# A change to a kernel

A Trainium2 kernel in raw Bass. Each change is traced through the code before it is run; then its result is given, and at the end why.

## The inputs

From the reference program:

~~~python
D_MODEL = 1024
BATCH = 1
SEQ = 512
DEPTH = 2
HEAD_DIM = 64
PLE_DIM = 256
GRID_W = 64
ROPE_THETA = 10000.0
RMS_EPS = 1e-6
D_FF = 2816
A_HEADS = 12
A_KV_HEADS = 4
A_GROUP = A_HEADS // A_KV_HEADS
A_RADIUS = 128
B_PAIRS = ((128, 1), (512, 4), (2048, 16))
B_SLOTS = 4
B_HEADS = B_SLOTS * len(B_PAIRS)
C_HEADS = D_MODEL // HEAD_DIM
NA_KH = 8
NA_KW = 16
A_Q = A_HEADS * HEAD_DIM
A_KV = A_KV_HEADS * HEAD_DIM
B_W = B_HEADS * HEAD_DIM
AB_IN = A_Q + 2 * A_KV + 3 * B_W
AB_OUT = A_Q + B_SLOTS * HEAD_DIM
C_IN = 3 * C_HEADS * HEAD_DIM
C_OUT = C_HEADS * HEAD_DIM
N_EVEN = (DEPTH + 1) // 2
N_ODD = DEPTH // 2
NEG_INF = -1e30
DEPTH_2 = 1
EPS = 1e-6
D_MIX = D_MODEL
HG_HEADS = 4
HG_DK = 128
HG_DV = 128
HG_WIDTH = HG_HEADS * HG_DV
HG_CHUNK = 64
NSA_HEADS = 8
NSA_KV_GROUPS = 2
NSA_HD = 64
NSA_WIDTH = NSA_HEADS * NSA_HD
NSA_KV = NSA_KV_GROUPS * NSA_HD
CMP_BLOCK = 32
CMP_STRIDE = 16
CMP_HIDDEN = 256
SEL_BLOCK = 64
N_SEL = 16
WINDOW = 512
Q_BLOCK = 128
TOP_K = 8
def setup_inputs(seed=0):
    out = dict(first_inputs(seed))
    for name, value in second_inputs(seed + 1).items():
        if name != "x":
            out[name + "_2"] = value
    return out
def setup_inputs(seed=0):
    import zlib
    import numpy as np
    out = dict(_drawn_inputs(seed))
    spreads = {}
    factors = {'sink_a': 56.32,
     'norm1_g_2': 2.969,
     'hg_norm_g_2': 16.467,
     'cmp_pos_k_2': 8.0,
     'cmp_b1_k_2': 60.97,
     'cmp_pos_v_2': 14.085,
     'cmp_b1_v_2': 64.0,
     'final_g_2': 7.93,
     'norm2_g_2': 4.7,
     'router_bias_2': 3.366}
    for name, (base, spread) in spreads.items():
        noise = np.random.default_rng([zlib.crc32(name.encode()), seed]).standard_normal(out[name].shape)
        drawn = base * np.exp(spread * noise) if base else spread * noise
        out[name] = __import__('jax').numpy.asarray(drawn.astype(out[name].dtype))
    for name, factor in factors.items():
        out[name] = (out[name] * factor).astype(out[name].dtype)
    return out
~~~

## The kernel

This version passes the check below. Parts that the changes do not touch are left out, as marked.

~~~python
from contextlib import ExitStack, contextmanager
import numpy as np
import concourse.bass as bass
from concourse import mybir
ALU = mybir.AluOpType
ACT = mybir.ActivationFunctionType
AX = mybir.AxisListType
F32 = mybir.dt.float32
F32R = mybir.dt.float32r
I32 = mybir.dt.int32
P = 128
T = 512
TT = T // P
D = 1024
KD = D // P
# ... lines 16 to 22 left out
N_EXP = 64
EXP_H = 256
TOP_K = 8
MAX_BLOCKS = T * TOP_K // P + N_EXP
# ... lines 27 to 68 left out
        self.eng, self.sem, self.n, self.turn = eng, sem, 0, None
# ... lines 70 to 85 left out
def block_kernel(nc, dr, out, stop_at=None):
    with ExitStack() as ctx:
        def sb(name, n):
            return ctx.enter_context(nc.sbuf_tensor(name, [P, n], F32))
        def sem(name):
            return ctx.enter_context(nc.semaphore(name))
# ... lines 92 to 102 left out
        big = sb("big", 16384)
# ... lines 104 to 106 left out
        mask = sb("mask", 3072)
# ... lines 108 to 113 left out
        std = sb("std", T)
# ... lines 115 to 117 left out
        small = sb("small", 512)
        cols = sb("cols", NCOL)
        mod = sb("mod", 64)
        ps_t = ctx.enter_context(nc.psum_tensor("ps", [P, 8 * T], F32))
# ... lines 122 to 126 left out
        sq, sil, tmp = tiles(sq_buf[:, :], T), tiles(sil_buf[:, :], T), tiles(tmp_buf[:, :], T)
        ps = tiles(ps_t[:, :], T)
# ... lines 129 to 268 left out
        mx = small[:, 0:8]
        negm = small[:, 8:16]
        den = small[:, 16:24]
        es = small[:, 24:26]
        fac = small[:, 32:40]
        rden = small[:, 40:48]
        p_in, p_upper, p_parted = sem("p_in"), sem("p_upper"), sem("p_parted")
        hg = {n: sem(f"hg_{n}") for n in ("mask_in", "sig", "ln_in", "ln", "diff", "e", "ql", "kl", "qk", "mul", "pv",
                                          "ex", "kx", "x_ps", "x_sb", "o_sq", "o_sum", "o_std", "o_out", "lbe")}
        cm = {n: sem(f"cm_{n}") for n in ("blk", "g1", "th", "hid", "kv")}
        rt = {n: sem(f"rt_{n}") for n in ("lg", "sig")}
        moe = {n: sem(f"moe_{n}") for n in ("sil", "hid", "dn", "sh")}
        tab = {n: sem(f"tab_{n}") for n in (
            "const_in",
# ... lines 283 to 288 left out
            "in",
            "blocks", "blocks_out", "row_in", "ready")}
        gathered = [sem(f"gathered{s}") for s in range(2)]
        raw_in = [[sem(f"raw_in{s}{j}") for j in range(3)] for s in range(2)]
# ... lines 293 to 309 stand in the diff
        raw_hi = [hid_buf[:, 2 * j * RAW:(2 * j + 1) * RAW] for j in range(3)]
        raw_lo = [hid_buf[:, (2 * j + 1) * RAW:(2 * j + 2) * RAW] for j in range(3)]
        xg = [sq_buf[:, :], tmp_buf[:, :]]
        xgt_hi, xgt_lo = ([tiles(b[:, s * D:(s + 1) * D], P) for s in range(2)] for b in (w_hi_buf, w_lo_buf))
        o_sb = [stage_buf[:, s * D:(s + 1) * D] for s in range(2)]
        ht_at = 16384 + NS * SCMAX
        hid_t_hi, hid_t_lo = ([tiles(hid_buf[:, ht_at + (2 * j + s) * EXP_H:ht_at + (2 * j + s + 1) * EXP_H], P)
                               for s in range(2)] for j in range(2))
        tok = big[:, 12288:16384].rearrange("p (t n) -> p t n", n=D)
# ... lines 319 to 337 stand in the diff
        def u(phase):
            return BASE[phase][0]
        hg_e = [tmp[:, 0, :], tmp[:, 1, :], s_buf[:, 5 * T:6 * T], s_buf[:, 6 * T:7 * T]]
        hg_kl, hg_ql = ([s_buf[:, (j + s) * T:(j + s + 1) * T] for s in range(2)] for j in (0, 2))
        hg_masked = [tiles(b[:, 4 * T:5 * T], P) for b in (s_buf, pt_buf)]
        X_PAIRS = [(a, b) for a in range(TT) for b in range(a + 1, TT)]
        STAGES = ["ffn1_0", "mix_0", "ffn2_0", "ple_0", "ffn1_1", "mix_1", "ffn2_1", "ple_1", "mix_2", "moe"]
# ... lines 345 to 369 left out
        def _(sp):
            for s in range(2):
                c = slice(s * KD // 2 * T, (s + 1) * KD // 2 * T)
                sp.dma_start(h_buf[:, c], dr["xT"][:, c]).then_inc(x_in[s], 16)
            def load(phase, turn, s):
                sp.dma_start(stage[s], dr[phase][bass.ds(2 * turn + s, 1), :, :].rearrange("a p n -> p (a n)")
# ... lines 376 to 397 left out
            def load_ada(m, first):
                if not first:
                    sp.wait_ge(ada["used"], m + 1 - ADA_S)
                sp.dma_start(ada_w[m % ADA_S], dr["ada"][m, :, :]).then_inc(ada_in[m % ADA_S], 16)
# ... lines 402 to 409 left out
            def att_mask(name, ap, n, after=None):
                if after is not None:
                    sp.wait_ge(*after)
                sp.dma_start(mask[:, 0:n], dr[ap]).then_inc(ATT[name]["mask_in"], 16)
            for st in STAGES:
# ... lines 415 to 418 left out
                elif st.startswith("ple"):
                    l = st[-1]
                    sp.wait_ge(h_ready, NORM_H[f"ple_{l}"])
                    sp.dma_start(p_buf, dr["pT"][int(l), :, :]).then_inc(p_in, 16)
# ... lines 423 to 433 left out
                elif st == "mix_1":
# ... lines 435 to 439 left out
                    for hd in range(16):
# ... lines 441 to 443 left out
                        for r in range(2):
                            sp.dma_start(mask[64 * r:64 * r + 64, b + 64 * r:b + 64 * r + 960],
                                         dr["rpb"][hd, :, :]).then_inc(c_bias_in[hd % 2], 16)
                        load_ada(ADA_UNITS[st][hd], False)
                    others("out_c")
                elif st == "mix_2":
# ... lines 450 to 452 left out
                    sp.dma_start(mask[:, 0:1024], dr["mask_h"]).then_inc(hg["mask_in"], 16)
                    stream("cmp")
                    att_mask("n", "mask_n", 641, (hg["o_out"], 4))
                    stream("out_2")
# ... lines 457 to 463 stand in the diff
                    sp.wait_ge(tab["blocks"], 1)
                    sp.dma_start(dr["block_e"].rearrange("a p -> p a"), block_e).then_inc(tab["blocks_out"], 16)
                    sp.wait_ge(tab["blocks_out"], 16)
                    sp.dma_start(block_row, dr["block_e"]).then_inc(tab["row_in"], 16)
                    sp.wait_ge(tab["row_in"], 16)
                    turns = sp.value_load(n_turns[0:1, 0:1], min_val=1, max_val=MAX_BLOCKS // 2)
                    def expert_of(b):
                        return sp.value_load(block_row[0:1, b], min_val=0, max_val=N_EXP - 1)
                    def load_raw(e, s, j):
                        src = dr["exp_dn" if j == 2 else "exp_gu"][bass.ds(e, 1), :, :].rearrange("a p n -> p (a n)")
# ... lines 474 to 480 left out
                    sp.wait_ge(moe["dn"], KD)
# ... lines 482 to 484 left out
                    for s in range(2):
                        e = expert_of(slice(s + 2, s + 3))
                        for j in range(2):
                            sp.wait_ge(raw_parted[j], s + 1)
                            load_raw(e, s, j)
                    with sp.Fori(0, turns) as i:
                        for s in range(2):
                            e = expert_of(bass.ds(i * 2 + (s + 2), 1))
                            sp.wait_ge(raw_parted[2], i * 2 + (s + 1))
                            load_raw(e, s, 2)
# ... lines 495 to 506 stand in the diff
                sp.wait_ge(out_done, 16 * TT)
            else:
                sp.wait_ge(h_ready, H_AT[stop_at])
# ... lines 510 to 512 left out
        def _(pe):
# ... lines 514 to 525 left out
            def norm_sum(name):
                if name in TILEWISE:
                    for k in range(KD):
                        pe.wait_ge(sq_ready, TILE_N[name] + k + 1)
                        nc.tensor.matmul(ps[:, SUM_BANK[name], :], ones[:, :], sq[:, k % 2, :], start=(k == 0), stop=(k == KD - 1)
# ... lines 531 to 634 left out
            def hgrn():
                q, kk = tiles(big[:, R_HQ:R_HF], T), tiles(big[:, R_HF:R_HG], T)
                v = tiles(big[:, R_VI:R_VSW], T)
                def values(i):
                    hd, lv = i // 8, i % 8
                    pe.wait_ge(hg["mul"], i + 1)
                    if lv == 0 and hd >= 2:
                        pe.wait_ge(hg["o_out"], hd - 1)
# ... lines 643 to 647 left out
                for i in range(33):
# ... lines 649 to 676 left out
                    if (lv == 2 and i > 8) or i == 32:
                        pe.wait_ge(hg["o_sq"], i // 8)
                        nc.tensor.matmul(ps[:, 6, :], ones[:, :], sq[:, 0, :], start=True, stop=True).then_inc(hg["o_sum"], 1)
# ... lines 680 to 742 left out
            def ranks():
                pe.wait_ge(tab["sel"], 1)
                pe.wait_ge(tab["const_in"], 16)
# ... lines 746 to 754 left out
            def fill_table():
                hb = tiles(s_buf[:, 1536:2560], T)
                for n in range(TT * TOP_K):
                    pe.wait_ge(tab["pairs"], n + 1)
                    nc.tensor.matmul(ps[:, 6, 0:2 * BLOCKS], at_r[n % 4], at_b[n % 4], start=(n == 0),
                                     stop=(n == TT * TOP_K - 1)).then_inc(tab["filled"], 1)
                    if n % 4 == 3:
                        shared_dn(n // 4, hb)
            def shared_dn(m, hb):
                j, t = m // TT, m % TT
                if m == 0:
                    pe.wait_ge(moe["hid"], 1)
                if t == 0:
                    pe.wait_ge(loaded[j], 16 * ((u("shared") + 4 + j) // 2 + 1))
                if m >= 4:
                    pe.wait_ge(moe["sh"], m - 3)
# ... lines 771 to 773 left out
                last.then_inc(moe["dn"], 1)
            def turn_tokens(s, n, landed):
                pe.wait_ge(gathered[s], landed)
                if n is not None:
                    pe.wait_ge(bk["xt"], n)
                for k in range(KD):
                    last = nc.tensor.transpose(ps[:, k // 4, (k % 4) * P:(k % 4) * P + P], xg[s][:, k * P:k * P + P], eye[:, :])
                last.then_inc(bk["tx"], 1)
            def gate_up(s, n):
                pe.wait_ge(bk["xt"], n + 1)
                for j in range(2):
                    pe.wait_ge(raw_parted[j], n + 1)
# ... lines 786 to 790 left out
                    last.then_inc(bk["gua" if j == 0 else "gu"], 1)
            def turn_hidden(s, n):
                pe.wait_ge(bk["hid"], n + 1)
                for j in range(2):
                    last = nc.tensor.transpose(ps[:, 3, j * P:j * P + P], hid_b[s][:, j * P:j * P + P], eye[:, :])
                last.then_inc(bk["ht"], 1)
            def routed():
                pe.wait_ge(tab["ready"], 1)
                turns_n = pe.value_load(n_turns[0:1, 0:1], min_val=1, max_val=MAX_BLOCKS // 2)
                pe.sem_inc(bk["dn"], 1)
                pe.sem_inc(bk["oev"], 2)
# ... lines 802 to 805 left out
                with pe.Fori(0, turns_n) as i:
                    for s in range(2):
                        turn_tokens(s, i * 2 + (s + 2), i * 16 + 32)
                        gate_up(1 - s, i * 2 + (s + 1))
                        pe.wait_ge(bk["hts"], i * 2 + (s + 1))
                        pe.wait_ge(raw_parted[2], i * 2 + (s + 1))
                        pe.wait_ge(bk["oev"], i * 2 + (s + 1))
# ... lines 813 to 818 left out
                        last.then_inc(bk["dn"], 1)
# ... lines 820 to 828 left out
            for st in STAGES:
# ... lines 830 to 873 left out
                elif st == "moe":
# ... lines 875 to 884 left out
                    pe.wait_ge(moe["sh"], KD)
                    routed()
        @block.scalar
        def _(act):
            link = Chain(act, act_own)
            act.dma_start(cols[:, :], dr["cols"]).then_inc(consts_in, 16)
            act.dma_start(rot[:, :], dr["rot"]).then_inc(consts_in, 16)
            act.dma_start(eye[:, :], dr["eye"]).then_inc(consts_in, 16)
# ... lines 893 to 902 left out
            def squares(name, ready, n):
                for k in range(KD):
# ... lines 905 to 910 left out
                    nc.scalar.activation(sq[:, k % 2, :], h[:, k, :], ACT.Square).then_inc(sq_ready, 1)
# ... lines 912 to 928 left out
            def ffn(st):
# ... lines 930 to 932 left out
                def work(i, j):
# ... lines 934 to 937 left out
                    else:
                        act.wait_ge(evac_done, i * 2 + (U + 4))
                        nc.scalar.activation(hid_buf[:, bass.ds(i * T, T)], tmp[:, 0, :], ACT.Copy).then_inc(hid_hi_ready, 1)
# ... lines 941 to 975 left out
            def hgrn_gates():
# ... lines 977 to 979 left out
                nc.scalar.activation(big[:, R_HG:R_NQ], big[:, R_HG:R_NQ], ACT.Silu).then_inc(hg["sig"], 1)
# ... lines 981 to 985 left out
            def hgrn():
                def head_norm(hd):
                    act.wait_ge(hg["pv"], 8 * (hd + 1))
                    nc.scalar.activation(sq[:, 0, :], ps[:, 4 + hd % 2, :], ACT.Square).then_inc(hg["o_sq"], 1)
# ... lines 990 to 1015 left out
            for st in STAGES:
# ... lines 1017 to 1051 left out
                elif st == "mix_2":
# ... lines 1053 to 1059 left out
                    nc.scalar.activation(small[:, 64:72], small[:, 64:72], ACT.Exp).then_inc(hg["lbe"], 1)
# ... lines 1061 to 1072 left out
                elif st == "moe":
                    def h_tokens(t):
                        act.wait_ge(tab["xt_ps"], t + 1)
                        b = 2 + 2 * (t % 2)
                        nc.scalar.activation(x_tok[:, t, :], ps_t[:, b * T:b * T + D], ACT.Copy).then_inc(tab["xt_sb"], 1)
# ... lines 1078 to 1088 left out
                    for t in range(TT):
                        act.wait_ge(tab["tok_ps"], t + 1)
                        nc.scalar.activation(tok[:, t, :], ps_t[:, 2 * (t % 2) * T:2 * (t % 2) * T + D], ACT.Copy
                                             ).then_inc(tab["tok_sb"], 1)
                    act.wait_ge(tab["tok_ps"], TT + 1)
                    nc.scalar.activation(g2_row, ps_t[:, 0:D], ACT.Copy).then_inc(tab["tok_sb"], 1)
# ... lines 1095 to 1102 left out
                    last.then_inc(moe["sil"], 1)
                    def shared_out(m):
                        act.wait_ge(moe["dn"], m + 1)
                        j, t = m // TT, m % TT
                        nc.scalar.activation(sh_tok[:, t, j * T:(j + 1) * T], ps[:, m % 4, :], ACT.Copy).then_inc(moe["sh"], 1)
# ... lines 1108 to 1112 left out
                    def tokens(s, n):
                        act.wait_ge(bk["tx"], n)
                        nc.scalar.activation(xgt_hi[s], tiles(ps_t[:, 0:D], P), ACT.Copy).then_inc(bk["xh"], 1)
                    def silu(s, n):
                        act.wait_ge(bk["gu"], n)
                        nc.scalar.activation(sil_b[s], ps[:, 2, 0:EXP_H], ACT.Silu).then_inc(bk["sil"], 1)
                    for m in range(KD):
                        shared_out(m)
                        if m == 3:
                            raw_part(0, 0, 16)
                        elif m == 5:
# ... lines 1124 to 1131 stand in the diff
                    silu(0, 1)
                    raw_part(1, 1, 16, (bk["gu"], 1))
                    with act.Fori(0, turns_n) as i:
                        for s in range(2):
                            n = i * 2 + s
                            act.wait_ge(bk["ht"], n + 1)
                            nc.scalar.activation(hid_t_hi[s], tiles(ps[:, 3, 0:EXP_H], P), ACT.Copy).then_inc(bk["hth"], 1)
                            tokens(s, n + 3)
                            raw_part(s, 2, i * 16 + 16, (bk["dn"], n + 1))
                            raw_part(s, 0, i * 16 + 32, (bk["gua"], n + 2))
# ... lines 1142 to 1148 stand in the diff
                        act.wait_ge(fin["sum"], t + 1)
                        nc.scalar.activation(sq_buf[:, :], sh_tok[:, t, :], ACT.Square, accum_out=ssq[:, t:t + 1]
                                             ).then_inc(fin["sq"], 1)
                        act.wait_ge(fin["sq"], t + 1)
                        nc.scalar.activation(sdev[:, t:t + 1], ssq[:, t:t + 1], ACT.Sqrt, bias=eps[:, 0:1], scale=1.0 / D
                                             ).then_inc(fin["std"], 1)
        @block.gpsimd
        def _(pool):
# ... lines 1157 to 1167 left out
            def ada_unit(m):
                pool.wait_ge(ada_in[m % ADA_S], 16 * (m // ADA_S + 1))
                o = ada_acc[m // 4 % len(ada_acc)]
                for j in range(2):
# ... lines 1172 to 1174 left out
                    if k > 0:
                        link(nc.gpsimd.tensor_tensor(o, o, w, ALU.add))
                pool.sem_inc(ada["used"], 1)
            def bias_mask(hd):
# ... lines 1179 to 1182 left out
                b = mask[:, a:a + 1024].rearrange("p (a n) -> p a n", n=64)
                last = nc.gpsimd.tensor_tensor(b, b, mask[:, None, 0:64].to_broadcast([P, 16, 64]), ALU.add)
# ... lines 1185 to 1196 left out
            for st in STAGES:
# ... lines 1198 to 1214 left out
                elif st != "moe":
# ... lines 1216 to 1221 left out
                else:
                    for k in range(2 * KD):
                        g = mod[:, 40 + k:41 + k] if k < KD else col("g_final")[:, k - KD:k - KD + 1]
                        last = nc.gpsimd.tensor_scalar(diag[:, k, :], eye[:, :], g, None, ALU.mult)
                    last.then_inc(tab["diag"], 1)
                    pool.wait_ge(tab["in"], 1)
# ... lines 1228 to 1262 stand in the diff
            dve.wait_ge(consts_in, 48)
            for s in range(2):
                dve.wait_ge(x_in[s], 16)
            dve.wait_ge(set_up, 1)
            dve.sem_inc(evac_done, 2)
            def clear_squares():
                link(nc.vector.memset(acc[:, :], 0.0))
            def add_square(hm):
                link(nc.vector.tensor_tensor(sq[:, 0, :], hm, hm, ALU.mult))
                link(nc.vector.tensor_tensor(acc[:, :], acc[:, :], sq[:, 0, :], ALU.add))
            def norm(name, dst):
                gain = col(f"g_{name}")
                dve.wait_ge(std_ready, NORM_N[name] + 1)
                link(nc.vector.reciprocal(rstd[:, :], std[:, :]))
# ... lines 1277 to 1280 left out
            def operand(name, shift=None):
                for k in range(KD):
# ... lines 1283 to 1286 left out
                    else:
                        ins = nc.vector.scalar_tensor_tensor(out=x_lo[:, k, :], in0=mixed[:, k, :], scalar=shift[:, k:k + 1],
                                                             in1=hi, op0=ALU.add, op1=ALU.subtract)
                    ins.then_inc(x_ready, 1)
            def residual(phase, name, factor, per=1, bank=0):
                U, n = BASE[phase]
                clear_squares()
                with link.loop(KD // 2, 4) as i:
                    for s in range(2):
                        dve.wait_ge(units_done, i * (2 * per) + (U + per * (s + 1)))
                        m = i * 2 + s
                        hm = h_buf[:, bass.ds(m * T, T)]
                        f = factor if isinstance(factor, float) else factor[:, bass.ds(m, 1)]
                        nc.vector.scalar_tensor_tensor(out=hm, in0=ps[:, bank + s, :], scalar=f, in1=hm,
                                                       op0=ALU.mult, op1=ALU.add).then_inc(h_ready, 1)
                        dve.wait_ge(h_ready, i * 2 + (H_AT[name] - KD + s + 1))
                        dve.sem_inc(evac_done, per)
                        add_square(hm)
                dve.sem_inc(acc_ready, 1)
            def modulation(g0, g1):
                dve.wait_ge(ada["ps"], g1)
                c = slice(4 * g0, 4 * g1)
                nc.vector.tensor_tensor(mod[:, c], ps[:, 5, c], col("b_ada")[:, c], ALU.add).then_inc(ada["read"], 1)
            def ffn(st):
# ... lines 1311 to 1314 left out
                with link.loop(NF, 0) as i:
# ... lines 1316 to 1319 left out
                    nc.vector.tensor_tensor(hid_buf[:, bass.ds(i * T + NF * T, T)], tmp[:, 0, :],
                                            hid_buf[:, bass.ds(i * T, T)].bitcast(F32), ALU.subtract).then_inc(hid_ready, 1)
# ... lines 1322 to 1331 left out
            def rope_units(phase, first, n, dst, scale):
                U = u(phase) + first
                with link.loop(n // 2, 6) as i:
                    for s in range(2):
                        dve.wait_ge(units_done, i * 2 + (U + s + 1))
                        link(rope_tile(ps[:, s, :], big[:, bass.ds(i * (2 * T) + (dst + s * T), T)], scale))
                        dve.sem_inc(evac_done, 1)
# ... lines 1339 to 1344 left out
            def token_units(phase, first, n, dst, pitch, width=256):
                U = u(phase)
                d = tiles(big[:, dst:dst + TT * pitch], pitch)
                for m in range(n):
# ... lines 1349 to 1352 left out
                    dve.sem_inc(evac_done, 2)
# ... lines 1354 to 1427 left out
            def compress():
                U = u("cmp")
                for kv in range(2):
# ... lines 1431 to 1437 left out
                    dve.sem_inc(evac_done, 4)
# ... lines 1439 to 1480 left out
            def hgrn():
# ... lines 1482 to 1514 left out
                def head_out(hd):
# ... lines 1516 to 1520 left out
                    nc.vector.tensor_tensor(mixed[:, hd, :], mixed[:, hd, :], tiles(big[:, R_HG:R_NQ], T)[:, hd, :],
                                            ALU.mult).then_inc(hg["o_out"], 1)
# ... lines 1523 to 1547 left out
            def router():
# ... lines 1549 to 1593 left out
                nc.vector.tensor_scalar(s_buf[:, 2560:2816], s_buf[:, 768:1024], IMM, None, ALU.is_equal).then_inc(tab["sel"], 1)
            def tables():
                wr, sel = tiles(s_buf[:, 1024:1280], N_EXP), tiles(s_buf[:, 2560:2816], N_EXP)
                pos, nth = s_buf[:, 2816:3072], tiles(s_buf[:, 3072:3328], N_EXP)
                terms = tiles(pt_buf[:, 0:3 * TOP_K * N_EXP], N_EXP)
                dve.wait_ge(tab["const_in"], 16)
# ... lines 1600 to 1602 left out
                nb, end, begin = small[:, 332:396], small[:, 396:460], small[:, 128:192]
                link(nc.vector.tensor_scalar(nb, count, 0.0, None, ALU.is_gt))
                for j in range(1, T // P):
                    link(nc.vector.scalar_tensor_tensor(out=nb, in0=count, scalar=float(j * P), in1=nb,
                                                        op0=ALU.is_gt, op1=ALU.add))
                link(nc.vector.tensor_tensor_scan(end, ones[:, 0:N_EXP], nb, 0.0, ALU.mult, ALU.add))
                link(nc.vector.tensor_tensor(begin, end, nb, ALU.subtract))
                be, nt = small[:, 460:461], small[:, 461:462]
# ... lines 1611 to 1614 left out
                link(nc.vector.tensor_scalar(be, be, float(N_EXP - 1), None, ALU.min))
# ... lines 1616 to 1618 left out
                link(nc.vector.tensor_scalar(blk, rank, float(P), None, ALU.is_ge))
                for j in range(2, T // P):
                    link(nc.vector.scalar_tensor_tensor(out=blk, in0=rank, scalar=float(j * P), in1=blk,
                                                        op0=ALU.is_ge, op1=ALU.add))
                link(nc.vector.scalar_tensor_tensor(out=pos, in0=blk, scalar=-float(P), in1=rank, op0=ALU.mult, op1=ALU.add))
                p3, b3 = tiles(pos, N_EXP), tiles(blk, N_EXP)
                link(nc.vector.tensor_tensor(b3, b3, begin[:, None, :].to_broadcast([P, TT, N_EXP]), ALU.add))
                for t in range(TT):
                    ins = nc.vector.tensor_tensor_scan(nth[:, t, :], ones[:, 0:N_EXP], sel[:, t, :], 0.0, ALU.mult, ALU.add)
                link(ins)
                link(nc.vector.tensor_tensor(nth, nth, sel, ALU.mult))
                for t in range(TT):
                    for k in range(TOP_K):
                        n = t * TOP_K + k
                        for c, (src, dst) in enumerate(((p3, slot_r), (b3, slot_b), (wr, slot_w))):
                            ins = nc.vector.scalar_tensor_tensor(
# ... lines 1635 to 1642 stand in the diff
                    ins = nc.vector.tensor_tensor(hb[:, j, :], sil[:, j, :], ps[:, 2 + j, :], ALU.mult)
                ins.then_inc(moe["hid"], 1)
                for n in range(TT * TOP_K):
                    if n >= 4:
                        dve.wait_ge(tab["filled"], n - 3)
                    r, b, w, t = slot_r[:, n:n + 1], slot_b[:, n:n + 1], slot_w[:, n:n + 1], n // TOP_K
                    nc.vector.tensor_scalar(at_r[n % 4], iota_t[:, 0:P], r, None, ALU.is_equal)
                    nc.vector.tensor_scalar(at_b[n % 4][:, 0:BLOCKS], iota_t[:, 0:BLOCKS], b, tok_no[:, t:t + 1],
                                            ALU.is_equal, ALU.mult)
# ... lines 1652 to 1658 stand in the diff
                    nc.vector.tensor_tensor(raw_lo[j], raw[s][j], raw_hi[j].bitcast(F32), ALU.subtract
                                            ).then_inc(raw_parted[j], 1)
                def hidden(s, b, n):
                    dve.wait_ge(bk["sil"], n)
                    nc.vector.scalar_tensor_tensor(out=hid_b[s], in0=sil_b[s], scalar=tab_w[:, b],
                                                   in1=ps[:, 2, EXP_H:2 * EXP_H], op0=ALU.mult, op1=ALU.mult).then_inc(bk["hid"], 1)
                def tokens(s, n):
                    dve.wait_ge(bk["xh"], n)
                    nc.vector.tensor_tensor(xgt_lo[s], tiles(ps_t[:, 0:D], P), xgt_hi[s].bitcast(F32), ALU.subtract
                                            ).then_inc(bk["xt"], 1)
                dve.wait_ge(tab["in"], 1)
                dve.sem_inc(tab["ready"], 1)
                turns_n = dve.value_load(n_turns[0:1, 0:1], min_val=1, max_val=MAX_BLOCKS // 2)
# ... lines 1672 to 1678 left out
                with dve.Fori(0, turns_n) as i:
                    for s in range(2):
                        n = i * 2 + s
                        dve.wait_ge(bk["hth"], n + 1)
                        nc.vector.tensor_tensor(hid_t_lo[s], tiles(ps[:, 3, 0:EXP_H], P), hid_t_hi[s].bitcast(F32),
                                                ALU.subtract).then_inc(bk["hts"], 1)
                        tokens(s, n + 3)
                        raw_part(s, 2, n + 1)
                        hidden(1 - s, bass.ds(i * 2 + (s + 1), 1), n + 2)
                        raw_part(s, 0, n + 3)
                        raw_part(s, 1, n + 3)
# ... lines 1690 to 1701 stand in the diff
                    link(nc.vector.reciprocal(sinv[:, t:t + 1], sdev[:, t:t + 1]))
                    for n in range(2):
                        c = slice(n * T, (n + 1) * T)
                        ins = nc.vector.scalar_tensor_tensor(out=x_tok[:, t, c], in0=y[:, c], scalar=sinv[:, t:t + 1],
                                                             in1=fin_row[n], op0=ALU.mult, op1=ALU.mult)
                    ins.then_inc(fin["y"], 1)
            for st in STAGES:
                if st.startswith("ffn"):
                    ffn(st)
                elif st.startswith("ple"):
# ... lines 1712 to 1716 left out
                    g = tiles(big[:, 0:8 * T], T)
                    U = u(f"pp_{l}")
                    dve.wait_ge(evac_done, U + 2)
                    for s in range(2):
                        dve.wait_ge(units_done, U + s + 1)
                        for m in range(4):
                            k = 4 * s + m
                            link(nc.vector.tensor_tensor(g[:, k, :], g[:, k, :], ps[:, k, :], ALU.mult))
                            nc.vector.tensor_tensor(h[:, k, :], h[:, k, :], g[:, k, :], ALU.add).then_inc(h_ready, 1)
                        dve.wait_ge(h_ready, H_AT[st] - KD + 4 * s + 4)
                        dve.sem_inc(evac_done, 1)
                elif st == "mix_0":
# ... lines 1729 to 1732 left out
                    token_units("v_ab", 0, 4, 20 * T, D)
                    dve.sem_inc(ATT["a"]["qkv"], 1)
                    dve.sem_inc(ATT["b"]["qkv"], 1)
                    dve.sem_inc(ATT["b"]["mask_in"], 16)
# ... lines 1737 to 1741 left out
                elif st == "mix_1":
# ... lines 1743 to 1747 left out
                    dve.sem_inc(ATT["c"]["qkv"], 1)
# ... lines 1749 to 1752 left out
                elif st == "mix_2":
# ... lines 1754 to 1760 left out
                    dve.sem_inc(h_ready, KD)
# ... lines 1762 to 1766 left out
                    for k in range(4):
# ... lines 1768 to 1771 left out
                        dve.sem_inc(evac_done, 1)
# ... lines 1773 to 1784 left out
                    dve.sem_inc(ATT["n"]["qkv"], 1)
# ... lines 1786 to 1803 left out
def _heads(w, order):
    return np.concatenate([w[:, a * HD:(a + 1) * HD] for a in order], axis=1)
def _constants():
    q, kk = np.arange(P)[:, None], np.arange(896)[None, :]
    off = kk - 384 - q
    near = kk[:, :384] - P - q
    where = lambda ok: np.where(ok, np.float32(0), np.float32(NEG)).astype(np.float32)
    mask_ab = np.concatenate([
        where(np.abs(near) <= 128), where(np.abs(near) <= 64),
        where((np.abs(off) <= 256) & (off % 4 == 0)), where((np.abs(off) <= 1024) & (off % 16 == 0))], axis=1)
    qj, kj = np.arange(64)[:, None], np.arange(64)[None, :]
# ... lines 1815 to 1817 left out
    pos = np.arange(T).reshape(TT, P).T[:, :, None]
    c = np.arange(32)[None, None, :]
    cmp_ok = (c * 16 + 31 <= pos) & (c < N_CMP)
    mask_n = np.concatenate([causal, where(cmp_ok).reshape(P, TT * 32)], axis=1)
    mask_n = np.concatenate([mask_n, (np.arange(P) >= 31).astype(np.float32)[:, None]], axis=1)
    s, t = np.arange(P)[:, None], np.arange(P)[None, :]
# ... lines 1824 to 1826 left out
        levels.append((s // (2 * half) == t // (2 * half)) & (s % (2 * half) < half) & (t % (2 * half) >= half))
    levels.append(s == t)
    mask_h = np.concatenate(levels, axis=1).astype(np.float32)
# ... lines 1830 to 1836 stand in the diff
    rot = np.concatenate([np.tile(co, (4, 1)), np.concatenate([si, -si, si, -si], axis=0)], axis=1)
    return dict(mask_ab=mask_ab, mask_c=mask_c, mask_n=mask_n, mask_h=mask_h, mask_m=mask_m, rot=rot,
                eye=np.eye(P, dtype=np.float32))
def _lay_out(i):
    f = lambda n: np.asarray(i[n])
    c = _constants()
    a = {k: c[k] for k in ("mask_ab", "mask_c", "mask_n", "mask_h", "mask_m", "rot", "eye")}
# ... lines 1844 to 1846 left out
    for l in range(2):
        for k, n in enumerate(("ffn1", "ffn2")):
            g, up = f(f"{n}_w_gate")[l], f(f"{n}_w_up")[l]
            both = np.concatenate([g.reshape(D, NF, 1, P), up.reshape(D, NF, 1, P)], axis=2).reshape(D, 2 * FF)
# ... lines 1851 to 1856 left out
    qa, ka, va, qb, kb, vb = np.split(w, [768, 1024, 1280, 2048, 2816], axis=1)
    a["in_ab"] = _units(np.concatenate([_heads(qa, order_a), qb, ka, kb], axis=1))
    a["v_ab"] = _halves(np.concatenate([va, vb], axis=1))
    w = f("w_out_ab")[0]
    a["out_ab"] = _units(np.concatenate([w[x * HD:(x + 1) * HD] for x in order_a] + [w[768:]], axis=0))
# ... lines 1862 to 1865 left out
    a["rpb"] = np.ascontiguousarray(np.stack([rpb[:, :, 63 - j:127 - j] for j in range(64)], axis=1)).reshape(16, 64, 960)
    a["ada"] = _units(f("w_ada_2")[0], T).reshape(12, P, 4, UNIT).transpose(0, 2, 1, 3).reshape(48, P, UNIT)
    order_n = [x for p in N_PAIRS for x in p]
    hq, hf, hi, hgt, nq, kc, vc, ks, vs, kw, vw, ng = np.split(
        f("w_in_2")[0], np.cumsum([512] * 5 + [128] * 6).tolist(), axis=1)
    a["in_2"] = _units(np.concatenate([hq, hf, hgt, _heads(nq, order_n), kc, vc, ks, kw], axis=1))
    a["tok_2"] = _halves(np.concatenate([hi, vs, vw, np.pad(ng, ((0, 0), (0, 232)))], axis=1))
# ... lines 1873 to 1875 left out
    a["out_2"] = _units(np.concatenate([w[:512]] + [w[512 + x * HD:512 + (x + 1) * HD] for x in order_n], axis=0))
    down = f("w_sh_dn_2")[0].reshape(2, P, 2, 512).transpose(2, 1, 0, 3).reshape(2, P, 1024)
    a["shared"] = np.concatenate([_units(f("w_sh_gu_2")[0]), down], axis=0)
    gu, dn = f("w_exp_gu_2")[0], f("w_exp_dn_2")[0]
    a["exp_gu"] = gu.reshape(N_EXP, KD, P, 2 * EXP_H).transpose(0, 2, 1, 3).reshape(N_EXP, P, -1)
    a["exp_dn"] = dn.reshape(N_EXP, 2, P, D).transpose(0, 2, 1, 3).reshape(N_EXP, P, -1)
# ... lines 1882 to 1894 left out
    a["cols"] = np.concatenate(parts, axis=1)
    assert a["cols"].shape == (P, NCOL)
    return {k: np.ascontiguousarray(v, dtype=v.dtype) for k, v in a.items()}
# ... lines 1898 to 1904 stand in the diff
def kernel(**inputs):
    import concourse.bacc as bacc
    from concourse.bass_utils import run_bass_kernel_spmd
# ... lines 1908 to 1911 left out
    return np.ascontiguousarray(r.results[0]["out_0"]).reshape(1, T, D)
~~~

## The check

Each version is built for the chip and then run in the instruction-level simulator with its race detector on. The run must end, and the outputs must be finite and agree with the reference within bounds. A version can fail by a data race, a semaphore race, a deadlock, NaN or inf, wrong values, a read of memory that it has not written, or a refusal by the build. The simulator fills memory that was never written with NaN and refuses most reads of bytes that still belong to an earlier tile.

## Change 1, to the kernel above

~~~diff
--- before.py
+++ after.py
@@ -293,17 +293,16 @@
         raw_upper = [sem(f"raw_upper{j}") for j in range(3)]
         raw_parted = [sem(f"raw_parted{j}") for j in range(3)]
         bk = {n: sem(f"bk_{n}") for n in (
-            "staged", "asked",
+            "staged", "asked", "aimed", "sent",
             "tx", "xh", "xt",
             "gua", "gu",
             "sil", "hid",
             "ht", "hth", "hts",
             "dn",
             "oev")}
-        o_out = [sem(f"o_out{s}") for s in range(2)]
-        ROWS = 12
-        row_in = [sem(f"row_in{r}") for r in range(ROWS // 4)]
-        fin = {n: sem(f"fin_{n}") for n in ("stored", "row", "sum", "sq", "std", "y")}
+        scattered, sums_out = sem("scattered"), sem("sums_out")
+        sums_in = [sem(f"sums_in{t}") for t in range(TT)]
+        fin = {n: sem(f"fin_{n}") for n in ("stored", "sum", "sq", "std", "y")}
         RAW = 2048
         raw = [[big[:, 12288:14336], big[:, 14336:16384], s_buf[:, 0:RAW]],
                [h_buf[:, 0:RAW], h_buf[:, RAW:2 * RAW], s_buf[:, RAW:2 * RAW]]]
@@ -319,19 +318,20 @@
         x_tok, sh_tok = (b[:, :].rearrange("p (t n) -> p t n", n=D) for b in (mixed_buf, xn_buf))
         diag = tiles(pt_buf[:, 0:2 * D], P)
         g2_row, fin_row = rot[:, 0:D], [std[:, :], rstd[:, :]]
-        rows = [big[:, r * D:(r + 1) * D] for r in range(ROWS)]
         sil_b, hid_b = ([sil_buf[:, (2 * j + s) * EXP_H:(2 * j + s + 1) * EXP_H] for s in range(2)] for j in range(2))
         slot_r, slot_b, slot_w = (pt_buf[:, 1920 + 32 * j:1952 + 32 * j] for j in range(3))
-        slot_f, slot_i = small[:, 0:32], small[:, 32:64].bitcast(I32)
         ssq, sdev, sinv = small[:, 64:68], small[:, 68:72], small[:, 72:76]
         before, iota_t = mask[:, 0:P], mask[:, P:P + T]
         iota_e2 = mask[:, 640:704]
         slot_no, tok_no = mask[:, 704:705], mask[:, 705:709]
         BLOCKS = MAX_BLOCKS + 4
         tab_f, tab_w = mask[:, 1024:1024 + BLOCKS], mask[:, 1024 + BLOCKS:1024 + 2 * BLOCKS]
+        tab_g = mask[:, 1024 + 2 * BLOCKS:1024 + 3 * BLOCKS]
         at_r = [mask[:, 1408 + P * j:1408 + P * (j + 1)] for j in range(4)]
         at_b = [mask[:, 1920 + 2 * BLOCKS * j:1920 + 2 * BLOCKS * (j + 1)] for j in range(4)]
+        pad_no, pad_at = mask[:, 709:710], mask[:, 710:711]
         idx = mask[:, 1400:1402].bitcast(I32)
+        aim = mask[:, 1402:1404].bitcast(I32)
         n_turns = mask[:, 1404:1405].bitcast(I32)
         block_e = mask[:, 1405:1406].bitcast(I32)
         block_row = mask[0:1, 2752:2752 + P].bitcast(I32)
@@ -457,7 +457,7 @@
                 elif st == "moe":
                     first_two("shared")
                     sp.wait_ge(h_ready, H_AT["mix_2"])
-                    sp.dma_start(mask[:, 0:709], dr["mask_m"]).then_inc(tab["const_in"], 16)
+                    sp.dma_start(mask[:, 0:711], dr["mask_m"]).then_inc(tab["const_in"], 16)
                     others("shared")
                     sp.wait_ge(tab["tok_sb"], TT)
                     sp.dma_start(dr["tok"].rearrange("(t p) n -> p t n", p=P), tok).then_inc(tab["tok_out"], 16)
@@ -495,12 +495,12 @@
                             e = expert_of(bass.ds(i * 2 + (s + 4), 1))
                             sp.wait_ge(raw_parted[0], i * 2 + (s + 3))
                             load_raw(e, s, 0)
-                            sp.wait_ge(bk["oev"], i * 2 + (s + 3))
-                            sp.dma_start(dr["slots"][bass.ds(i * 2 + s, 1), :, :].rearrange("a p n -> p (a n)"), o_sb[s].bitcast(I32)
-                                         ).then_inc(o_out[s], 16)
                             sp.wait_ge(raw_parted[1], i * 2 + (s + 3))
                             load_raw(e, s, 1)
             if stop_at is None:
+                sp.wait_ge(fin["stored"], 1)
+                for t in range(TT):
+                    sp.dma_start(sh_tok[:, t, :], dr["y"][t * P:(t + 1) * P, :]).then_inc(sums_in[t], 16)
                 for t in range(TT):
                     sp.wait_ge(fin["y"], t + 1)
                     sp.dma_start(out[t * P:(t + 1) * P, :], x_tok[:, t, :]).then_inc(out_done, 16)
@@ -1124,8 +1124,9 @@
                             raw_part(0, 1, 16)
                     act.wait_ge(tab["blocks"], 1)
                     turns_n = act.value_load(n_turns[0:1, 0:1], min_val=1, max_val=MAX_BLOCKS // 2)
-                    for s in range(2):
-                        act.sem_inc(o_out[s], 16)
+                    act.wait_ge(moe["sh"], KD)
+                    act.dma_start(dr["y"][0:T, :].rearrange("(t p) n -> p t n", p=P), sh_tok).then_inc(sums_out, 16)
+                    act.sem_inc(bk["sent"], 1)
                     tokens(0, 1)
                     tokens(1, 2)
                     raw_part(1, 0, 16, (bk["gua"], 1))
@@ -1142,7 +1143,7 @@
                             silu(1 - s, n + 2)
                             raw_part(s, 1, i * 16 + 32, (bk["gu"], n + 2))
                             act.wait_ge(bk["dn"], n + 2)
-                            act.wait_ge(o_out[s], i * 16 + 16)
+                            act.wait_ge(bk["sent"], i * 2 + (s + 1))
                             b = 4 + 2 * s
                             nc.scalar.activation(o_sb[s], ps_t[:, b * T:b * T + D], ACT.Copy).then_inc(bk["oev"], 1)
                     for t in range(TT):
@@ -1228,35 +1229,41 @@
                     turns_n = pool.value_load(n_turns[0:1, 0:1], min_val=1, max_val=MAX_BLOCKS // 2)
                     pool.wait_ge(tab["tok_out"], 16)
                     def gather(s, b, n):
-                        nc.gpsimd.tensor_copy(idx[:, s:s + 1], tab_f[:, b]).then_inc(bk["staged"], 1)
+                        nc.gpsimd.tensor_copy(idx[:, s:s + 1], tab_g[:, b]).then_inc(bk["staged"], 1)
                         pool.wait_ge(bk["staged"], n)
                         pool.sem_inc(bk["asked"], 1)
                         nc.gpsimd.indirect_dma_start(
                             out=xg[s], out_offset=None, in_=dr["tok"],
                             in_offset=bass.IndirectOffsetOnAxis(ap=idx[:, s:s + 1], axis=0)).then_inc(gathered[s], 16)
+                    def scatter(s, b, n):
+                        pool.wait_ge(bk["oev"], n + 2)
+                        pool.wait_ge(scattered, n * 16)
+                        nc.gpsimd.tensor_copy(aim[:, s:s + 1], tab_f[:, b]).then_inc(bk["aimed"], 1)
+                        pool.wait_ge(bk["aimed"], n + 1)
+                        pool.sem_inc(bk["sent"], 1)
+                        nc.gpsimd.indirect_dma_start(
+                            out=dr["y"], out_offset=bass.IndirectOffsetOnAxis(ap=aim[:, s:s + 1], axis=0),
+                            in_=o_sb[s], in_offset=None, compute_op=ALU.add).then_inc(scattered, 16)
                     for s in range(2):
                         gather(s, slice(s, s + 1), s + 1)
                     pool.wait_ge(bk["tx"], 1)
                     gather(0, slice(2, 3), 3)
+                    nc.gpsimd.tensor_copy(aim[:, 0:1], pad_at).then_inc(bk["aimed"], 1)
+                    pool.wait_ge(moe["sh"], KD)
+                    pool.wait_ge(bk["aimed"], 1)
+                    nc.gpsimd.indirect_dma_start(
+                        out=dr["y"], out_offset=bass.IndirectOffsetOnAxis(ap=aim[:, 0:1], axis=0),
+                        in_=sh_tok[:, 0, :], in_offset=None).then_inc(scattered, 16)
+                    pool.wait_ge(sums_out, 16)
                     with pool.Fori(0, turns_n) as i:
                         for s in range(2):
                             pool.wait_ge(bk["tx"], i * 2 + (s + 2))
                             gather(1 - s, bass.ds(i * 2 + (s + 3), 1), i * 2 + (s + 4))
+                            scatter(s, bass.ds(i * 2 + s, 1), i * 2 + (s + 1))
                     pool.wait_ge(gathered[0], turns_n * 16 + 32)
                     pool.wait_ge(gathered[1], turns_n * 16 + 16)
-                    pool.wait_ge(bk["ht"], turns_n * 2 + 1)
-                    pool.wait_ge(raw_parted[0], turns_n * 2 + 2)
-                    pool.wait_ge(raw_parted[1], turns_n * 2 + 2)
-                    for s in range(2):
-                        pool.wait_ge(o_out[s], turns_n * 16 + 16)
+                    pool.wait_ge(scattered, turns_n * 32 + 16)
                     pool.sem_inc(fin["stored"], 1)
-                    pool.wait_ge(fin["stored"], 1)
-                    for n in range(TT * TOP_K):
-                        if n >= ROWS:
-                            pool.wait_ge(fin["row"], n - ROWS + 1)
-                        nc.gpsimd.indirect_dma_start(
-                            out=rows[n % ROWS].bitcast(I32), out_offset=None, in_=dr["slots"].rearrange("b p n -> (b p) n"),
-                            in_offset=bass.IndirectOffsetOnAxis(ap=slot_i[:, n:n + 1], axis=0)).then_inc(row_in[n // 4 % 3], 16)
         @block.vector
         def _(dve):
             link = Chain(dve, dve_own)
@@ -1635,8 +1642,6 @@
                                 out=terms[:, 3 * k + c, :], in0=nth[:, t, :], scalar=float(k + 1), in1=src[:, t, :],
                                 op0=ALU.is_equal, op1=ALU.mult, accum_out=dst[:, n:n + 1])
                     link(ins)
-                link(nc.vector.scalar_tensor_tensor(out=slot_f, in0=slot_b, scalar=float(P), in1=slot_r, op0=ALU.mult, op1=ALU.add))
-                nc.vector.tensor_copy(slot_i, slot_f)
                 dve.wait_ge(moe["sil"], 1)
                 hb = tiles(s_buf[:, 1536:2560], T)
                 for j in range(2):
@@ -1652,7 +1657,11 @@
                     nc.vector.tensor_scalar(at_b[n % 4][:, BLOCKS:2 * BLOCKS], iota_t[:, 0:BLOCKS], b, w,
                                             ALU.is_equal, ALU.mult).then_inc(tab["pairs"], 1)
                 dve.wait_ge(tab["filled"], TT * TOP_K)
-                nc.vector.tensor_copy(mask[:, 1024:1024 + 2 * BLOCKS], ps[:, 6, 0:2 * BLOCKS]).then_inc(tab["in"], 1)
+                nc.vector.tensor_copy(tab_w, ps[:, 6, BLOCKS:2 * BLOCKS])
+                link(nc.vector.tensor_scalar(tab_f, ps[:, 6, 0:BLOCKS], 0.0, pad_no, ALU.is_equal, ALU.mult))
+                link(nc.vector.scalar_tensor_tensor(out=tab_f, in0=tab_f, scalar=-1.0, in1=ps[:, 6, 0:BLOCKS],
+                                                    op0=ALU.add, op1=ALU.add))
+                nc.vector.tensor_scalar(tab_g, tab_f, float(T - 1), None, ALU.min).then_inc(tab["in"], 1)
             def routed():
                 def raw_part(s, j, n):
                     dve.wait_ge(raw_upper[j], n)
@@ -1690,12 +1699,7 @@
             def combine():
                 for t in range(TT):
                     y = sh_tok[:, t, :]
-                    for k in range(TOP_K):
-                        n = t * TOP_K + k
-                        if n % 4 == 0:
-                            dve.wait_ge(row_in[n // 4 % 3], 64 * (n // ROWS + 1))
-                        nc.vector.tensor_tensor(y, y, rows[n % ROWS], ALU.add).then_inc(fin["row"], 1)
-                        dve.wait_ge(fin["row"], n + 1)
+                    dve.wait_ge(sums_in[t], 16)
                     link(nc.vector.tensor_tensor(y, y, g2_row, ALU.mult))
                     nc.vector.tensor_tensor(y, y, x_tok[:, t, :], ALU.add).then_inc(fin["sum"], 1)
                     dve.wait_ge(fin["std"], t + 1)
@@ -1830,7 +1834,7 @@
     number = np.arange(P, dtype=np.float32)[:, None]
     mask_m = np.concatenate([(s < t).astype(np.float32), np.tile(np.arange(T, dtype=np.float32), (P, 1)),
                              np.tile(2 * np.arange(N_EXP, dtype=np.float32), (P, 1)),
-                             number, number + P * np.arange(TT, dtype=np.float32)], axis=1)
+                             number, number + P * np.arange(TT, dtype=np.float32) + 1, number + T + 1, number + T], axis=1)
     inv = (np.float32(10000.0) ** (-np.arange(32, dtype=np.float32) / np.float32(32))).astype(np.float32)
     ang = np.arange(T, dtype=np.float32)[None, :] * inv[:, None]
     co, si = np.cos(ang).astype(np.float32), np.sin(ang).astype(np.float32)
@@ -1898,7 +1902,7 @@
 def _program(nc, arrays, stop_at=None):
     dr = {n: nc.dram_tensor(f"in_{n}", a.shape, F32, kind="ExternalInput").ap() for n, a in arrays.items()}
     dr["tok"] = nc.dram_tensor("tokens", [T, D], F32, kind="Internal").ap()
-    dr["slots"] = nc.dram_tensor("slot_rows", [MAX_BLOCKS, P, D], I32, kind="Internal").ap()
+    dr["y"] = nc.dram_tensor("expert_sums", [T + P, D], F32, kind="Internal").ap()
     dr["block_e"] = nc.dram_tensor("block_experts", [1, P], I32, kind="Internal").ap()
     out = nc.dram_tensor("out_0", [T, D], F32, kind="ExternalOutput").ap()
     block_kernel(nc, dr, out, stop_at)
~~~

### Trace

1. Hunks in order.
   - Semaphores: `aimed`, `sent`, `scattered`, `sums_out`, `sums_in[4]` are added (8); `o_out[2]`, `row_in[3]` and `fin["row"]` are removed (6).
   - `rows`, `slot_f` and `slot_i` go. `tab_g`, `pad_no`, `pad_at` and `aim` come, all in `mask`.
   - SP: the constant load is 711 wide. The slot stores go, and four loads of `dr["y"]` into `sh_tok` come after `stored`.
   - ACT: one store of `sh_tok` to `y[0:T]`, one `sent` increment, and a new guard on `o_sb`.
   - Pool: gather uses `tab_g`; `scatter` is new; a first scatter fills pad rows; the tail waits are cut.
   - DVE: slot indices go, the table evacuation becomes four operations, and `combine` waits on `sums_in[t]`.
   - `mask_m` gains two columns and `tok_no` gains 1. DRAM `slots` becomes `y`, [640, 1024] F32.

2. Space in `mask`. `MAX_BLOCKS` = 512*8/128+64 = 96, so `BLOCKS` = 100. `tab_f` is 1024..1124, `tab_w` 1124..1224, `tab_g` 1224..1324. `idx` is 1400..1402, `aim` 1402..1404, `n_turns` 1404, `block_e` 1405, `at_r` from 1408, `at_b` 1920..2720, `block_row` 2752..2880. No two overlap. Constant columns are 128+512+64+1+4+1+1 = 711, matching `mask[:, 0:711]`, with `pad_no` at 709 and `pad_at` at 710.

3. Are table values right? A filled slot holds token+1 (1..512); an empty slot holds 0, since every product there is zero. `tab_f` first becomes (ps==0)*pad_no, then tab_f-1+ps. Filled: 0-1+token+1 = token. Empty on partition p: p+513-1+0 = p+512. The largest row is 639, inside 640. `tab_g` clamps to 511, inside `dr["tok"]`. Empty slots keep weight 0, so they add zeros to pad rows.

4. Could one scatter name a row twice? The Trainium skill states that repeated destination rows in one accumulating scatter lose additions. Here pad rows differ by partition, and a block holds one expert's tokens, each once. Values are unique inside each DMA.

5. Operands. `tensor_scalar(tab_f, ps[...], 0.0, pad_no, ...)` has one PSUM tensor and an SBUF [P,1] scalar. The `scalar_tensor_tensor` takes `tab_f` from SBUF and only `in1` from PSUM, so the limit of one PSUM input is respected. `link` orders both dependent steps on `tab_f`. `tab_w` is written first on the same FIFO engine as the final operation that increments `tab["in"]`, and `hidden` runs after that wait. `pad_no` arrived under `tab["const_in"]`, waited for in `tables`. Bank 6 is read after `filled` reaches 32; routed matmuls start only after `tab["ready"]`.

6. Pool prologue. After three gathers `staged` is 3. `aim[:, 0:1]` is copied from `pad_at`, `aimed` = 1, and that wait precedes the scatter of `sh_tok[:, 0, :]`. `moe["sh"]` >= 8 means ACT has written all of `sh_tok`. This fills y[512:640]. ACT's DMA fills y[0:512], also behind `moe["sh"]`. Could these two writes race, being unordered with one another? Their actual rows are disjoint; only a checker that took the scatter as the whole tensor would object, and no printed line shows one. Both are complete before accumulation: `pool.wait_ge(sums_out, 16)` and `pool.wait_ge(scattered, 16)` in the first scatter.

7. Scatter counts. Turn m calls `scatter` with n = m+1.
   - m=0: `oev` >= 3 (PE gives 2, evacuation 0 gives 1), `scattered` >= 16, `aimed` >= 2, `sent` becomes 2, `scattered` heads for 32.
   - m=1: `oev` >= 4, `scattered` >= 32, `aimed` >= 3, `sent` becomes 3.
   - m=10: `oev` >= 13, `scattered` >= 176 = 16+10*16, `aimed` >= 12.
   - Last, m=2*turns-1: the tail wait is turns*32+16, which is the first scatter plus 2*turns more.

   Each scatter is issued only after all earlier ones have the full count, so at most one accumulate is in flight, as the warning on accumulates touching the same bytes requires. No partial increments of two DMAs mix in `scattered`.

8. Reuse of `o_sb[s]` and `aim[:, s]`. `sent` rises when a scatter is issued, not completed; does ACT overwrite data in flight? Before evacuation m, ACT waits `sent` >= m+1, given by scatter m-1. That increment follows Pool's wait for `scattered` >= m*16, which includes scatter m-2, the previous user of the slot. For m=2: `sent` >= 3 follows `scattered` >= 32, so scatter 0 is finished. `aim[:, s]` is rewritten after the same wait; for m=0 it covers the pad scatter. ACT's own first increment cannot be confused with Pool's: Pool's first needs evacuation 0, itself after that wait.

9. Deadlock? Pool m=0 waits `tx` >= 2, gathers column 3, then needs evacuation 0. That needs `dn` >= 2 from PE turn 0, whose `gathered[0]` >= 32 was met in the prologue and whose `oev` >= 1 was preset. PE turn 1 needs `gathered[1]` >= 32, from Pool m=0's gather ahead of its scatter. PE turn 2 needs `gathered[0]` >= 48, from Pool m=1, after scatter 0 was sent; that depends only on turn 0. Evacuation 1 needs scatter 0 sent. A middle trip has the same shift, with no back edge. Last gather column at 48 turns: 94+1+3 = 98, under 100.

10. Removed waits. SP's `oev` and `o_out` protected the slot store, now absent; each raw load keeps its own `raw_parted` wait. Pool's tail waits on `ht`, `raw_parted` and `o_out` protected `rows` over `big` and the slot rows. The tail now writes `sh_tok`, `x_tok`, `sq_buf` and small columns. Is `sq_buf`, also `xg[0]`, still being gathered or transposed? `stored` follows both `gathered` tail waits, and ACT's last `tokens` waited for `tx` before its Square. That closes it.

11. Readback. SP waits `fin["stored"]`, which follows `sums_out` and all scatters, so both prior readers of `sh_tok` are finished and `y` is complete. `sums_in[t]` is separate for each t and is waited at 16 before DVE reads. The result is shared output plus expert rows, summed in fp32 before `g2_row`, as the removed loop did.

12. Types. The accumulate and the indirect copies are on Pool, where the skill places accumulation. `y` is F32 and loads carry no transpose. Declarations of `xn_buf` and `stage_buf` are left out, but DVE uses `y` without a bitcast where split tiles need one.

13. Weighing: no fault was found. The riskiest access is the accumulate into `dr["y"]`, closed by `pool.wait_ge(scattered, n * 16)` and `pool.wait_ge(sums_out, 16)`. The residue is how a checker treats the pad scatter beside ACT's store. A pass is expected.

Verdict before the run: it passes the check (chance of passing: 81 in 100).

### Result

The version passed the check. It also gave the right result on a Trainium2 chip.

## Why change 1 passed

A near version failed with a semaphore race:

~~~text
SemaphoreRace: Activation (I-10633) waits for semaphore $234 scattered >= 16, which can be met by Activation (I-10579) (incremented it to 16) and also by Activation (I-10580) (incremented it to 32): on hardware the wait may pass after either.
~~~

From that version to this one (the hunks that bear on the fault; 5 others are left out):

~~~diff
--- before.py
+++ after.py
@@ -301,5 +301,5 @@
             "dn",
             "oev")}
-        scattered = sem("scattered")
+        scattered, sums_out = sem("scattered"), sem("sums_out")
         sums_in = [sem(f"sums_in{t}") for t in range(TT)]
         fin = {n: sem(f"fin_{n}") for n in ("stored", "sum", "sq", "std", "y")}
@@ -1125,6 +1126,6 @@
                     turns_n = act.value_load(n_turns[0:1, 0:1], min_val=1, max_val=MAX_BLOCKS // 2)
                     act.wait_ge(moe["sh"], KD)
-                    act.dma_start(dr["y"][0:T, :].rearrange("(t p) n -> p t n", p=P), sh_tok).then_inc(scattered, 16)
-                    act.dma_start(dr["y"][T:T + P, :], sh_tok[:, 0, :]).then_inc(scattered, 16)
+                    act.dma_start(dr["y"][0:T, :].rearrange("(t p) n -> p t n", p=P), sh_tok).then_inc(sums_out, 16)
+                    act.sem_inc(bk["sent"], 1)
                     tokens(0, 1)
                     tokens(1, 2)
@@ -1143,5 +1144,5 @@
                             raw_part(s, 1, i * 16 + 32, (bk["gu"], n + 2))
                             act.wait_ge(bk["dn"], n + 2)
-                            act.wait_ge(scattered, i * 32 + 16 * (s + 1))
+                            act.wait_ge(bk["sent"], i * 2 + (s + 1))
                             b = 4 + 2 * s
                             nc.scalar.activation(o_sb[s], ps_t[:, b * T:b * T + D], ACT.Copy).then_inc(bk["oev"], 1)
@@ -1238,7 +1238,7 @@
                     def scatter(s, b, n):
                         pool.wait_ge(bk["oev"], n + 2)
-                        pool.wait_ge(scattered, n * 16 + 16)
+                        pool.wait_ge(scattered, n * 16)
                         nc.gpsimd.tensor_copy(aim[:, s:s + 1], tab_f[:, b]).then_inc(bk["aimed"], 1)
-                        pool.wait_ge(bk["aimed"], n)
+                        pool.wait_ge(bk["aimed"], n + 1)
                         pool.sem_inc(bk["sent"], 1)
                         nc.gpsimd.indirect_dma_start(
@@ -1249,4 +1249,11 @@
                     pool.wait_ge(bk["tx"], 1)
                     gather(0, slice(2, 3), 3)
+                    nc.gpsimd.tensor_copy(aim[:, 0:1], pad_at).then_inc(bk["aimed"], 1)
+                    pool.wait_ge(moe["sh"], KD)
+                    pool.wait_ge(bk["aimed"], 1)
+                    nc.gpsimd.indirect_dma_start(
+                        out=dr["y"], out_offset=bass.IndirectOffsetOnAxis(ap=aim[:, 0:1], axis=0),
+                        in_=sh_tok[:, 0, :], in_offset=None).then_inc(scattered, 16)
+                    pool.wait_ge(sums_out, 16)
                     with pool.Fori(0, turns_n) as i:
                         for s in range(2):
@@ -1256,5 +1263,5 @@
                     pool.wait_ge(gathered[0], turns_n * 16 + 32)
                     pool.wait_ge(gathered[1], turns_n * 16 + 16)
-                    pool.wait_ge(scattered, turns_n * 32 + 32)
+                    pool.wait_ge(scattered, turns_n * 32 + 16)
                     pool.sem_inc(fin["stored"], 1)
         @block.vector
~~~

The place most easily broken is the counting on `scattered`. The rule comes from the message: a wait fails when different increments can meet it. The Trainium skill gives the ground: a DMA's 16 arrives in parts, so two DMAs in flight on one semaphore can fill each other's count.

The near version let ACT issue two stores, `dr["y"][0:T, :]` and `dr["y"][T:T + P, :]`, both with `.then_inc(scattered, 16)`. ACT then waited `scattered, i * 32 + 16 * (s + 1)`, which is 16 on the first trip. The message names exactly that wait, met by I-10579 or by I-10580; these are the two stores, the only increments of `scattered` by ACT in the lines shown.

Here the large store counts on `sums_out`. The pad rows become a Pool scatter, the first and only early DMA on `scattered`. Each later scatter passes `pool.wait_ge(scattered, n * 16)` before it is issued: 16 for the first, 32 for the second. So one DMA at a time is in flight on that semaphore. ACT no longer waits on it; `act.wait_ge(bk["sent"], i * 2 + (s + 1))` guards `o_sb`. For its third evacuation, `sent` >= 3 follows Pool's wait for 32, so the first accumulate out of `o_sb[0]` has landed. The chip run agrees; no chip run of the near version is shown.

The trace in hindsight. The forecast was right. Steps 7 and 8 decided it: at most one DMA in flight on `scattered`, and `sent` ordered behind the full count of the scatter that last used the slot. Recounted: n = 11 gives `oev` >= 13, `scattered` >= 176 and `aimed` >= 12; the tail is turns*32+16; the last gather column is 98 of 100. The result settles the doubt in steps 6 and 13: the checker accepts the pad scatter beside ACT's store. Step 9 rested partly on PE's prologue, steps 10 and 12 on buffer declarations, lines that are left out.

To carry over. When a change puts several DMAs of one issuing engine on one semaphore, check that each is issued only after the full count of the previous one, or that no wait asks for a count that lies between them; a store for which neither holds needs its own semaphore, or a wait that makes one of the two hold.
